# A change to a kernel

A Trainium2 kernel in raw Bass. Each change is traced through the code before it is run; then its result is given, and at the end why.

## The inputs

From the reference program:

~~~python
D_MODEL = 2048
BATCH = 1
SEQ = 256
DEPTH = 1
ATTN_WIDTH = D_MODEL // 2
ATTN_HEAD_DIM = 128
N_ATTN_HEADS = ATTN_WIDTH // ATTN_HEAD_DIM
SSM_WIDTH = D_MODEL - ATTN_WIDTH
SSM_HEAD_DIM = 64
N_SSM_HEADS = SSM_WIDTH // SSM_HEAD_DIM
N_SSM_GROUPS = 2
SSM_HEADS_PER_GROUP = N_SSM_HEADS // N_SSM_GROUPS
D_STATE = 128
SSM_CONV = 4
SSM_CHUNK = 256
SSM_CONV_CH = SSM_WIDTH + 2 * N_SSM_GROUPS * D_STATE
MOBA_BLOCK = 256
MOBA_TOPK = 3
MOBA_Q_CHUNK = 32
REL_BUCKETS = 32
REL_MAX_DIST = 128
FFN_DIM = 5632
FFN_CONV = 3
IN_COLS = 3 * ATTN_WIDTH + 2 * SSM_WIDTH + 2 * N_SSM_GROUPS * D_STATE + N_SSM_HEADS
EPS = 1e-6
GRID_W = 64
MEM_LEN = 256
NA_HEADS = 8
NA_HEAD_DIM = 128
NA_WIDTH = NA_HEADS * NA_HEAD_DIM
NA_ROWS_MAX = 8
NA_COLS = 16
MLA_HEADS = 8
MLA_Q_RANK = 512
MLA_KV_RANK = 256
MLA_NOPE_DIM = 128
MLA_ROPE_DIM = 64
MLA_V_DIM = 128
MLA_QK_DIM = MLA_NOPE_DIM + MLA_ROPE_DIM
MLA_WIDTH = MLA_HEADS * MLA_V_DIM
ROPE_THETA = 10000.0
Q_BLOCK = 128
X_HEADS = 4
def setup_inputs(seed=0):
    out = dict(first_inputs(seed))
    for name, value in second_inputs(seed + 1).items():
        if name != "x":
            out[name + "_2"] = value
    return out
def setup_inputs(seed=0):
    import zlib
    import numpy as np
    out = dict(_drawn_inputs(seed))
    spreads = {}
    factors = {'norm_mix_g': 2.761,
     'conv_ssm_b': 8.0,
     'd_skip': 4.111,
     'ssm_norm_g': 3.47,
     'norm_ffn_g': 3.278,
     'conv_ffn_b': 8.0,
     'ln_mix_2': 2.926,
     'q_norm_2': 8.0,
     'kv_norm_2': 4.916,
     'na_out_norm_2': 5.122,
     'mla_out_norm_2': 5.479,
     'ln_mem_2': 8.0,
     'mem_norm_2': 8.0,
     'ln_ffn_2': 5.037,
     'final_norm_2': 2.789}
    for name, (base, spread) in spreads.items():
        noise = np.random.default_rng([zlib.crc32(name.encode()), seed]).standard_normal(out[name].shape)
        drawn = base * np.exp(spread * noise) if base else spread * noise
        out[name] = __import__('jax').numpy.asarray(drawn.astype(out[name].dtype))
    for name, factor in factors.items():
        out[name] = (out[name] * factor).astype(out[name].dtype)
    return out
~~~

## The kernel

This version passes the check below. Parts that the changes do not touch are left out, as marked.

~~~python
from contextlib import ExitStack
import numpy as np
import concourse.bass as bass
from concourse import mybir
F32 = mybir.dt.float32
F32R = mybir.dt.float32r
I32 = mybir.dt.int32
ALU = mybir.AluOpType
ACT = mybir.ActivationFunctionType
AX_X = mybir.AxisListType.X
P = 128
D = 2048
S = 256
# ... lines 14 to 20 left out
SLOTS = 4
# ... lines 22 to 36 left out
H0 = {k: 2 * v for k, v in T0.items()}
# ... lines 38 to 40 left out
G0, _g = {}, 0
for _name, _n in GROUPS:
    G0[_name] = _g
# ... lines 44 to 97 left out
def block_program(nc, stream, ada, xT, memT, vecs, consts, onehot, relb, rpb_dram, out, rel_dram,
                  k_dram, v_dram):
    ctx = ExitStack()
    with ctx:
        def sb(name, shape, dt=F32):
            return ctx.enter_context(nc.sbuf_tensor(name, shape, dt))
        def sem(name):
            return ctx.enter_context(nc.semaphore(name))
        raw = sb("raw", [P, RAW, TILE])
# ... lines 107 to 114 stand in the diff
        vec = sb("vec", [P, NVEC])
        con = sb("con", [P, NCONST])
        ones = sb("ones", [P, P])
        mod = sb("mod", [P, 6, 16])
        small = sb("small", [P, 64])
        stage_v = sb("stage_v", [P, 1024])
        dts = sb("dts", [P, 12, 32])
# ... lines 122 to 135 left out
        sq = work[:, 0:2048].rearrange("p (r n) -> p r n", r=2)
        tmp = work[:, 2048:4096].rearrange("p (r n) -> p r n", r=2)
        bias = work[:, 0:1024].rearrange("p (r n) -> p r n", r=2)
        logit = work[:, 1024:2048].rearrange("p (r n) -> p r n", r=2)
        prob = work[:, 2048:3072].rearrange("p (r n) -> p r n", r=2)
        probT = work[:, 3072:4096].rearrange("p (r n) -> p r n", r=2)
        conv = work[:, 0:2048].rearrange("p (r c t) -> p r c t", r=2, t=S)
        mix_m = work[:, 768:1536].rearrange("p (r n) -> p r n", r=2)
        seg_in = work[:, 1536:2304].rearrange("p (r n) -> p r n", r=2)
        gram = work[:, 2304:3072].rearrange("p (g n) -> p g n", g=2)
        ps = ctx.enter_context(nc.psum_tensor("ps", [P, 8, 512], F32))
        tab_row = stage_v[0:8, 0:REL]
        def xtok(t, lo, n):
            half, at = lo // 512, lo % 512
            return stage_v[:, lo:lo + n] if t == 0 else v_r[:, half, 512 + at:512 + at + n]
        scratch = arena[:, 14336:15360]
        row_a, row_b, row_c = rstd[:, 0:S], rstd[:, S:2 * S], rstd[:, 2 * S:3 * S]
# ... lines 153 to 159 left out
        def over_chunks(row, n):
            return row.unsqueeze(1).broadcast_to([P, n, S])
# ... lines 162 to 183 left out
        half_used = sem("half_used")
        evac = [sem("evac0"), sem("evac1")]
# ... lines 186 to 209 left out
        rot_ready, rot_done = sem("rot_ready"), sem("rot_done")
        out_ready, s_out = sem("out_ready"), sem("s_out")
        sq2_ready, sq2_done = sem("sq2_ready"), sem("sq2_done")
        r_ready, r_summed, row_ready = sem("r_ready"), sem("r_summed"), sem("row_ready")
        tok_ps, tok_ready = sem("tok_ps"), sem("tok_ready")
# ... lines 215 to 220 stand in the diff
        def const(name, a=0, b=None):
            width = dict(CONST)[name]
# ... lines 223 to 228 stand in the diff
            return ps[:, 4 + 2 * c:6 + 2 * c, :].rearrange("p b (c t) -> p (b c) t", t=S)
        def ada_slot(i):
            if i < 2:
                return ada_ring[:, i]
            return arena[:, 8192 + 1024 * (i - 2):8192 + 1024 * (i - 1)]
        def head_out(u, chunks):
            if chunks == 1:
                return ps[:, 6 + u % 2:7 + u % 2, 0:S]
            return acc(u)[:, 0:chunks, :]
# ... lines 238 to 243 left out
        def _(sp):
            def stream_tile(t, first=False, i=None, step=4):
                if not first:
                    sp.wait_ge(lo_ready, 2 * t - 2 * RAW + 2 if i is None else i * 2 * step + (2 * t - 2 * RAW + 2))
                sp.dma_start(raw[:, t % RAW], stream[t if i is None else i * step + t])\
# ... lines 249 to 300 left out
            stream_tiles(165, T0["down"] + 6)
            stream_tiles(T0["down"] + 6, T0["win2"])
# ... lines 303 to 307 left out
            stream_tiles(T0["gu"] + 6, TILES)
# ... lines 309 to 313 left out
        def _(pool):
            pool.memset(ones[:, :], 1.0).then_inc(ones_ready, 1)
            def low_part(h, i=None):
                pool.wait_ge(hi_ready, h + 1 if i is None else i * 8 + (h + 1))
# ... lines 318 to 325 left out
        def _(act):
            def hi(h, base):
# ... lines 328 to 330 left out
                act.wait_ge(raw_landed[tile_slot], count if h is None else h * 2 + count)
                if h is not None or base >= SLOTS:
                    act.wait_ge(half_used, n - SLOTS + 1)
                act.copy(w_hi[:, base % 4],
                         raw[:, tile_slot, (base % 2) * HALF:(base % 2 + 1) * HALF]).then_inc(hi_ready, 1)
            def his(base, n, h=None):
                for i in range(n):
                    hi(h, base + i)
            def group_done(halves):
                act.wait_ge(half_used, halves)
# ... lines 341 to 350 left out
            def operand(name, q, at, free):
                k = tmp_before(name) + q
                act.wait_ge(tmp_ready, k + 1)
                act.wait_ge(half_used, free)
                act.copy(a_hi[:, at:at + 4, :], tmp_of(k)).then_inc(ah_ready, 1)
# ... lines 356 to 383 left out
            def copies(u):
                act.wait_ge(pt_ready, u + 1)
                act.copy(probT[:, u % 2, :], ps[:, 6 + u % 2, :]).then_inc(pt_copied, 1)
            def head_operand(u, queries, at, gain, free):
# ... lines 388 to 390 left out
                act.wait_ge(half_used, free)
                act.activation(a_hi[:, at, :], o, ACT.Copy, scale=gain).then_inc(ah_ready, 1)
# ... lines 393 to 414 left out
            def slice_out(n):
                if n:
                    act.wait_ge(ada_summed, n)
                for p in range(2):
                    act.wait_ge(ada_used, 32 * n + 31 + p)
                    act.copy(ada_acc[:, p * 1024:(p + 1) * 1024], ada_part(p)).then_inc(acc_out, 1)
# ... lines 421 to 484 left out
            def conv_silu(G, dst, par):
                act.wait_ge(evac[G % 2], G // 2 + 1)
                act.activation(dst, conv[:, par], ACT.Silu).then_inc(silu_ready, 1)
# ... lines 488 to 499 left out
            for j in range(2):
# ... lines 501 to 504 left out
                act.activation(z_r[:, 4 * j:4 * j + 4, :], acc(G), ACT.Silu).then_inc(evac[G % 2], 1)
# ... lines 506 to 511 left out
            def qkv_out(g):
                G = G0["qkv"] + g
                group_done(hq + 8 * g + 8)
                if g < 4:
                    act.copy(region(0, 16)[:, 4 * g:4 * g + 4, :], acc(G)).then_inc(evac[G % 2], 1)
                else:
                    j = g - 4
                    act.copy(v_r[:, :, 512 * j:512 * j + 512], acc_tok(G)).then_inc(evac[G % 2], 1)
            def mixs_high(q):
                act.wait_ge(y_scaled, q + 1)
                act.wait_ge(half_used, hq + 46 + 2 * q)
                act.copy(a_hi[:, 8 + 4 * q:12 + 4 * q, :], z_r[:, 4 * q:4 * q + 4, :]).then_inc(ah_ready, 1)
# ... lines 524 to 541 left out
            for tt in range(2):
                for hf in range(2):
                    act.wait_ge(xt_ready, 2 * tt + hf + 1)
                    act.copy(xtok(tt, hf * 512, 512), ps[:, 4 + 2 * tt + hf, :]).then_inc(xt_copied, 1)
# ... lines 546 to 576 left out
            def residual_ready(name):
                def wait(q):
                    if name in ("down", "down2") and q >= 2:
                        act.wait_ge(evac_b, 2 * (name == "down2") + q - 1)
# ... lines 581 to 584 left out
            ha, hu = H0["wa"], H0["up"]
# ... lines 586 to 597 left out
            for p in range(8):
                act.wait_ge(fs_ready, p + 1)
                act.wait_ge(half_used, hu)
                for j in range(2):
                    c = 2 * p + j
                    ins = act.activation(a_hi[:, c, :], ffn_pair(p)[:, j, :], ACT.Identity, bias=mod[:, 4, c:c + 1])
                ins.then_inc(fh_ready, 1)
            his(hu + 4, 4)
# ... lines 606 to 622 stand in the diff
            def down(name, between):
                base = H0[name]
                def hidden_there(n):
                    if name == "down":
                        act.wait_ge(hid_ready, 2 * n)
                    else:
                        for G in (G0["gu"] + 2 * n - 2, G0["gu"] + 2 * n - 1):
                            act.wait_ge(evac[G % 2], G // 2 + 1)
                for n in range(2):
                    hidden_there(n + 1)
                    act.wait_ge(half_used, base - 6 + 2 * n)
                    hidden_high(n)
                his(base + 4, 4)
                for n in range(2, 22):
                    if n <= 10:
                        hidden_there(n + 1)
                    act.wait_ge(half_used, base + 4 * (n - 1))
                    hidden_high(n)
                    his(base + 4 * n, 4)
                    between(n)
# ... lines 643 to 647 left out
            def fin_operand(q, free):
                residual_ready("down")(q)
# ... lines 650 to 690 left out
            def side(i):
# ... lines 692 to 694 left out
                if i == 2:
                    act.wait_ge(tmp_ready, t_qkv + 1)
                    act.wait_ge(half_used, hw2 + 58)
                    act.copy(a_hi[:, 8:12, :], ckv_r[:, 0:4, :]).then_inc(ah_ready, 1)
                if i == 3:
                    act.wait_ge(tmp_ready, t_qkv + 2)
                    act.wait_ge(half_used, hw2 + 59)
                    act.copy(a_hi[:, 12:14, :], ckv_r[:, 4:6, :]).then_inc(ah_ready, 1)
# ... lines 703 to 761 left out
            def copies_x(u):
                act.wait_ge(pt_ready, u + 1)
                act.copy(probT[:, u % 2, :], ps[:, 5, :]).then_inc(pt_copied, 1)
            def xo_high(q, src):
                act.wait_ge(half_used, hx + 26 + 2 * q)
                act.copy(a_hi[:, 4 * q:4 * q + 4, :], src).then_inc(ah_ready, 1)
            for x in range(4):
                h0 = hx + 8 * x + 8
# ... lines 770 to 776 left out
                his(h0 + 6, 2)
# ... lines 778 to 780 left out
                his(h0 + 8, 1)
                act.wait_ge(o_ready, u + 1)
                if x < 2:
                    act.copy(qx_r[:, 4 * x:4 * x + 4, :], x_out()).then_inc(o_evac, 1)
                else:
                    xo_high(x, x_out())
                his(h0 + 9, 2)
            ho, hg = H0["xo"], H0["gu"]
# ... lines 789 to 800 left out
            his(hg, 2)
            operand("lnffn", 2, 8, ho + 30)
            his(hg + 2, 2)
            ffn_gain(3)
            operand("lnffn", 3, 12, ho + 32)
            his(hg + 4, 2)
            square2(K0["lnffn"] + 2, res_quad(2))
            his(hg + 6, 1)
            square2(K0["lnffn"] + 3, res_quad(3))
            his(hg + 7, 5)
            def gate_silu(par, g, i=None):
# ... lines 812 to 826 stand in the diff
            def fin2_between(n):
                if n in (14, 17):
                    fin2_square((n - 14) // 3)
            down("down2", fin2_between)
            fin2_square(2)
            fin2_square(3)
        @block.tensor
        def _(pe):
            def wait_half(h, i=None, step=0):
                pe.wait_ge(lo_ready, h + 1 if i is None else i * step + (h + 1))
            def half_T(h, out4, c0, first, last, chunks=4, inc=True):
                for k in range(2):
                    for f in range(chunks):
                        w = slice(k * 512 + f * P, k * 512 + (f + 1) * P)
                        o = out4[:, f, :]
                        pe.matmul(o, w_hi[:, h % SLOTS, w], a_hi[:, c0 + k, :], start=first and k == 0 and f % 2 == 0,
                                  stop=False, skip_group_check=True)
                        pe.matmul(o, w_hi[:, h % SLOTS, w], a_lo[:, c0 + k, :], start=False, stop=False,
                                  skip_group_check=True)
# ... lines 846 to 851 stand in the diff
                        w = slice(k * 512, k * 512 + width)
                        a = slice(t * P, (t + 1) * P)
                        pe.matmul(out2[:, t, 0:width], a_hi[:, c0 + k, a], w_hi[:, h % SLOTS, w],
                                  start=first and k == 0, stop=False, skip_group_check=True)
                        pe.matmul(out2[:, t, 0:width], a_lo[:, c0 + k, a], w_hi[:, h % SLOTS, w],
                                  start=False, stop=False, skip_group_check=True)
                        mm = pe.matmul(out2[:, t, 0:width], a_hi[:, c0 + k, a], w_lo[:, h % SLOTS, w],
                                       start=False, stop=last and k == 1, skip_group_check=True)
                mm.then_inc(half_used, 1)
            def al_quad(k):
                pe.wait_ge(al_ready, k)
            def group(kind, G, h0, al=None, i=None, chunks=4):
                n = G // 2
                pe.wait_ge(evac[G % 2], n if i is None else i + n) if (i is not None or n) else None
                for s in range(8):
                    wait_half(h0 + s, i, 16)
                    if al is not None and s % 2 == 0:
                        al_quad(al + s // 2 + 1)
                    if kind == "T":
                        half_T(h0 + s, acc(G), 2 * s, s == 0, s == 7, chunks)
                    else:
                        half_N(h0 + s, acc_tok(G), 2 * s, s == 0, s == 7)
            def groups(kind, name, a, b, al=None):
                G, h = G0[name], H0[name]
                if al is not None:
                    group(kind, G + a, h + 8 * a, al)
                    a += 1
                if (b - a) // 2 >= 2:
                    n = (b - a) // 2
                    with pe.Fori(0, n) as i:
                        group(kind, G + a, h + 8 * a, i=i)
                        group(kind, G + a + 1, h + 8 * a + 8, i=i)
                    a += 2 * n
                for g in range(a, b):
                    group(kind, G + g, h + 8 * g)
            def half_of(kind, name, n, per=8, c0=0, al=None):
                g, s = n // per, n % per
                G, h = G0[name] + g, H0[name] + n
                if s == 0:
                    pe.wait_ge(evac[G % 2], G // 2)
                wait_half(h)
                if al is not None and s % 2 == 0:
                    al_quad(al + s // 2 + 1)
                if kind == "T":
                    half_T(h, acc(G), c0 + 2 * s, s == 0, s == per - 1)
                else:
                    half_N(h, acc_tok(G), c0 + 2 * s, s == 0, s == per - 1)
            def ada_sum(s, bank=7):
                if s < 3:
                    pe.wait_ge(acc_out, 2 * s + 2)
                else:
                    pe.wait_ge(ada_used, 32 * (s + 1))
                if s:
                    pe.wait_ge(mod_ready, s)
                for c in range(16):
                    mm = pe.matmul(ps[:, bank, c:c + 1], ada_acc[:, c * P:(c + 1) * P], ones[:, 0:1],
                                   start=True, stop=True, skip_group_check=True)
                mm.then_inc(ada_summed, 1)
            def row_sums(name, *sums_):
                pe.wait_ge(r_ready, NORM[name])
                for o, parts in sums_:
                    for k, r in enumerate(parts):
                        mm = pe.matmul(o, ones[:, :], r, start=k == 0, stop=k == len(parts) - 1,
                                       skip_group_check=True)
                mm.then_inc(r_summed, 1)
            def transposed(src, o):
                for t in range(2):
                    mm = pe.transpose(o[:, t * P:(t + 1) * P], src[:, t * P:(t + 1) * P], ident)
                mm.then_inc(tok_ps, 1)
# ... lines 921 to 944 left out
            groups("T", "xs", 0, 2, al=al_before("mix"))
# ... lines 946 to 949 left out
            for t in range(2):
                for k in range(16):
# ... lines 952 to 954 left out
                    pe.matmul(o, a_hi[:, k, a], w_hi[:, h % 4, w], start=k == 0, stop=False,
                              skip_group_check=True)
                    pe.matmul(o, a_lo[:, k, a], w_hi[:, h % 4, w], start=False, stop=False,
                              skip_group_check=True)
                    mm = pe.matmul(o, a_hi[:, k, a], w_lo[:, h % SLOTS, w], start=False, stop=k == 15,
                                   skip_group_check=True)
            mm.then_inc(half_used, 2)
            groups("T", "bz", 0, 3)
# ... lines 963 to 975 left out
            for t in range(2):
                for hf in range(2):
                    for c in range(4):
                        mm = pe.transpose(ps[:, 4 + 2 * t + hf, c * P:(c + 1) * P],
                                          xs_r[:, 4 * hf + c, t * P:(t + 1) * P], ident)
                    mm.then_inc(xt_ready, 1)
# ... lines 982 to 984 left out
            for g in range(2):
                pe.matmul(ps[:, 4 + g, 0:S], bc_r[:, g, 0:P], bc_r[:, 2 + g, :], start=True, stop=True,
                          skip_group_check=True)
                pe.matmul(ps[:, 4 + g, S:S + P], bc_r[:, g, P:S], bc_r[:, 2 + g, P:S], start=True,
                          stop=True, skip_group_check=True).then_inc(gram_ready, 1)
            tri, after = const("tri"), const("after")
            def segment(h):
# ... lines 992 to 999 left out
                pe.matmul(o[:, P:S], ones[:, :], r[:, S:S + P], start=False, stop=True,
                          skip_group_check=True)
                pe.matmul(o[:, S:S + P], after, r[:, S:S + P], start=True, stop=True,
                          skip_group_check=True).then_inc(seg_summed, 1)
            def state_out(h):
# ... lines 1005 to 1014 left out
                pe.matmul(o[:, P:S], xtok(1, h * 64, 64), m[:, S:S + P], start=False, stop=True,
                          skip_group_check=True).then_inc(y_ready, 1)
# ... lines 1017 to 1029 left out
            def scores(u):
# ... lines 1031 to 1037 left out
                for qt in range(2):
                    o = ps[:, 4 + u % 2, qt * S:(qt + 1) * S]
                    a = slice(qt * P, (qt + 1) * P)
                    if u < 16:
                        mm = pe.matmul(o, q_r[:, h, a], k_r[:, h, :], start=True, stop=True, skip_group_check=True)
                    else:
                        lo = 64 * (h % 2)
                        pe.matmul(o, qn_r[:, h, a], kn_r[:, h, :], start=True, stop=False, skip_group_check=True)
                        mm = pe.matmul(o, ckv_r[lo:lo + 64, h // 2, a], ckv_r[lo:lo + 64, 6, :], start=False,
                                       stop=True, skip_group_check=True)
                mm.then_inc(s_ready, 1)
# ... lines 1049 to 1051 left out
            def turn(u):
# ... lines 1053 to 1056 left out
                for kt in range(2):
                    for qt in range(2):
                        mm = pe.transpose(ps[:, 6 + u % 2, kt * S + qt * P:kt * S + (qt + 1) * P],
                                          prob[:, u % 2, qt * S + kt * P:qt * S + (kt + 1) * P], ident)
                mm.then_inc(pt_ready, 1)
            def values(u):
# ... lines 1063 to 1068 left out
                for kt in range(2):
                    mm = pe.matmul(o, v[:, kt, h * P:(h + 1) * P], probT[:, u % 2, kt * S:(kt + 1) * S],
                                   start=kt == 0, stop=kt == 1, skip_group_check=True)
                mm.then_inc(o_ready, 1)
# ... lines 1073 to 1091 left out
            for n in range(16):
                if n == 12:
                    pe.wait_ge(al_ready, moba_at(7) + 1)
                    ada_sum(4)
                if n < 4:
                    al_quad(moba_at(2 * n + 1) + 1)
                half_of("T", "wa", n, 4, 0)
            pe.wait_ge(row_ready, 2)
            pe.wait_ge(r_ready, NORM["ffn"])
            for k in range(3):
                pe.matmul(ps[:, 4, 0:S], ones[:, :], early(k), start=k == 0, stop=False, skip_group_check=True)
            for p in range(2):
                if p:
                    pe.wait_ge(sq2_ready, K0["ffn"] + 4)
                else:
                    pe.wait_ge(last_sq, 1)
                for j in range(2 * p, 2 * p + 2):
                    mm = pe.matmul(ps[:, 4, 0:S], ones[:, :], sq2(K0["ffn"] + 3)[:, j, :], start=False, stop=j == 3,
                                   skip_group_check=True)
# ... lines 1111 to 1120 stand in the diff
                def step(half, n, i, first, last):
                    par = n % 2
                    base_n = base + 4 * n
                    pe.wait_ge(hl_ready, hs0 + n + 1 if i is None else i * 2 + (hs0 + n + 1))
                    for s in range(4):
                        cg, kp = s // 2, s % 2
                        if first and kp == 0 and half == 0:
                            pe.wait_ge(evac[sets[cg]], (G + cg) // 2)
                        if first and s == 0 and half == 1:
                            pe.wait_ge(mod_ready, len(ADA_ORDER))
                        wait_half(base_n + s, i, 8)
                        half_T(base_n + s, outs[half][cg], par * 4 + 2 * kp, first and kp == 0,
                               last and kp == 1)
# ... lines 1134 to 1143 stand in the diff
                G, h = win2_group(g), H0["win2"] + n
                if s == 0:
                    pe.wait_ge(evac[G % 2], G // 2)
                wait_half(h)
                if g == 0 and s % 2 == 0:
                    al_quad(al_before("lnmix") + s // 2 + 1)
                c0 = (2 * s + 8) % 16
                if g < 6:
                    half_T(h, acc(G), c0, s == 0, s == 7, 3 if g == 1 else 4)
                else:
                    half_N(h, acc_tok(G), c0, s == 0, s == 7)
            def rotate(name, G, chunks):
                pe.wait_ge(evac[G % 2], G // 2)
                for j, c in enumerate(chunks):
                    mm = pe.matmul(acc(G)[:, j, :], const("rot"), ckv_r[:, c, :], start=True, stop=True,
                                   skip_group_check=True)
                mm.then_inc(rot_ready, 1)
# ... lines 1161 to 1167 left out
            transposed(row_a, ps[:, 7, 0:S])
# ... lines 1169 to 1251 left out
            def scores_x(u):
# ... lines 1253 to 1256 left out
                for qt in range(2):
                    for c in range(4):
                        mm = pe.matmul(ps[:, 4, qt * S:(qt + 1) * S], qx_r[:, 4 * x + c, qt * P:(qt + 1) * P],
                                       kx_r[:, 4 * x + c, :], start=c == 0, stop=c == 3, skip_group_check=True)
                mm.then_inc(s_ready, 1)
            def turn_x(u):
                pe.wait_ge(p_ready, u + 1)
                pe.wait_ge(pt_copied, u)
                for kt in range(2):
                    for qt in range(2):
                        mm = pe.transpose(ps[:, 5, kt * S + qt * P:kt * S + (qt + 1) * P],
                                          prob[:, u % 2, qt * S + kt * P:qt * S + (kt + 1) * P], ident)
                mm.then_inc(pt_ready, 1)
            def values_x(u):
# ... lines 1271 to 1276 left out
                for c in range(4):
                    for kt in range(2):
                        w = slice((4 * x + c) * P, (4 * x + c + 1) * P)
                        mm = pe.matmul(x_out()[:, c, :], vx_r[:, kt, w], probT[:, u % 2, kt * S:(kt + 1) * S],
                                       start=kt == 0, stop=kt == 1, skip_group_check=True)
                mm.then_inc(o_ready, 1)
# ... lines 1283 to 1287 left out
            for x in range(4):
                half, n0 = (xq_half, 8 * x + 8) if x < 3 else (xo_half, 0)
                half(n0)
                half(n0 + 1)
                scores_x(24 + x)
                for n in range(2, 5):
                    half(n0 + n)
                turn_x(24 + x)
                half(n0 + 5)
                if x < 3:
                    half(n0 + 6)
                values_x(24 + x)
                for n in range(7 if x < 3 else 6, 8):
                    half(n0 + n)
            for n in range(8, 32):
                xo_half(n)
            Gg = G0["gu"]
            for n in range(7):
# ... lines 1306 to 1312 stand in the diff
        def _(dve):
            linked = [0]
            def link(ins):
                linked[0] += 1
                ins.then_inc(dve_step, 1)
            def settle(extra=None):
                dve.wait_ge(dve_step, linked[0] if extra is None else extra + linked[0])
            def chunked(ap):
                return ap.rearrange("p (c t) -> p c t", t=S)
            def ada_row(n):
# ... lines 1323 to 1334 left out
                else:
                    dve.wait_ge(ada_used, n - 1)
                    ins = dve.scalar_tensor_tensor(out=a, in0=ada_slot(n % ring), scalar=ck, in1=a,
                                                   op0=ALU.mult, op1=ALU.add)
# ... lines 1339 to 1344 left out
            def ada_mod(s, bank=7):
                dve.wait_ge(ada_summed, s + 1)
                sl = ADA_ORDER[s]
                dve.tensor_tensor(mod[:, s, :], ps[:, bank, 0:16], col("b_ada", 16 * sl, 16), ALU.add)\
                   .then_inc(mod_ready, 1)
                dve.wait_ge(mod_ready, s + 1)
                if sl in (1, 4):
                    g = col("mix_g" if sl == 1 else "ffn_g", 0, 16)
                    dve.scalar_tensor_tensor(out=mod[:, s, :], in0=mod[:, s, :], scalar=1.0, in1=g,
                                             op0=ALU.add, op1=ALU.mult).then_inc(mod_scaled, 1)
                    dve.wait_ge(mod_scaled, 1 if sl == 1 else 2)
# ... lines 1356 to 1375 left out
            def add_up(k, dst, n=4):
                dve.wait_ge(sq2_ready, k + 1)
                dve.tensor_reduce(dst, sq2(k, n).rearrange("p c t -> p t c"), AX_X, ALU.add).then_inc(sq2_done, 1)
# ... lines 1379 to 1394 left out
            def out_rows(dst, G, row, halves, n=4):
                dve.wait_ge(half_used, halves)
                dve.tensor_tensor(dst, acc(G)[:, 0:n, :], over_chunks(row, n), ALU.mult).then_inc(evac[G % 2], 1)
# ... lines 1398 to 1440 left out
            def heads_sum(n, src, dst):
                dve.wait_ge(hsq_ready, n)
                dve.tensor_reduce(dst, src.rearrange("p c t -> p t c"), AX_X, ALU.add).then_inc(r_ready, 1)
            def residual(q, src, halves, signal, gate=None):
                dve.wait_ge(half_used, halves)
# ... lines 1446 to 1454 left out
            def down(name, hs0, residual_of, between):
                for n in range(22):
                    dve.wait_ge(hs_ready, hs0 + n + 1)
                    quad, a = n % 11, (n % 2) * 4
                    dve.tensor_tensor(a_lo[:, a:a + 4, :], hidden[:, 4 * quad:4 * quad + 4, :],
                                      a_hi[:, a:a + 4, :].bitcast(F32), ALU.subtract).then_inc(hl_ready, 1)
                    if n == 12:
                        for c in range(2):
                            G = G0[name] + c
                            residual_of(c, acc(G), H0[name] + 44, evac[G % 2], G // 2 + 1)
                    between(n)
                for c in range(2):
                    residual_of(2 + c, acc_b(c), H0[name] + 86 + 2 * c, evac_b, 2 * (name == "down2") + c + 1)
            def convolve(dst, src, w, b, taps, signal, extra=None):
                for c in range(4):
                    link(dve.tensor_scalar(dst[:, c, :], src[:, c, :], w(c, taps - 1), b(c), ALU.mult,
                                           ALU.add))
                for shift in range(1, taps):
                    settle(extra)
                    for c in range(4):
                        ins = dve.scalar_tensor_tensor(out=dst[:, c, shift:S], in0=src[:, c, 0:S - shift],
                                                       scalar=w(c, taps - 1 - shift),
                                                       in1=dst[:, c, shift:S], op0=ALU.mult, op1=ALU.add)
                        if shift < taps - 1:
                            link(ins)
                ins.then_inc(signal, 1)
            def conv_ssm(name, g, j, par):
                G = G0[name] + g
                dve.wait_ge(half_used, H0[name] + 8 * g + 8)
# ... lines 1484 to 1554 left out
            dve.wait_ge(half_used, H0["dt"] + 2)
# ... lines 1556 to 1675 left out
            def wa_out(q, a, b):
                G = G0["wa"] + q
                dve.wait_ge(half_used, ha + 4 * q + 4)
# ... lines 1679 to 1693 left out
            ada_mod(4)
# ... lines 1695 to 1703 left out
            root(v, ps[:, 4, S:2 * S], row_a)
            def ffn_scaled(p):
                for j in range(2):
                    c = 2 * p + j
                    ins = dve.scalar_tensor_tensor(out=ffn_pair(p)[:, j, :], in0=res[:, c, :], scalar=mod[:, 3, c:c + 1],
                                                   in1=row_a, op0=ALU.mult, op1=ALU.mult)
                ins.then_inc(fs_ready, 1)
            def ffn_low(p):
                dve.wait_ge(fh_ready, p + 1)
                for j in range(2):
                    c = 2 * p + j
                    ins = dve.scalar_tensor_tensor(out=a_lo[:, c, :], in0=ffn_pair(p)[:, j, :], scalar=mod[:, 4, c:c + 1],
                                                   in1=a_hi[:, c, :].bitcast(F32), op0=ALU.add, op1=ALU.subtract)
                ins.then_inc(fl_ready, 1)
            ffn_scaled(0)
            ffn_scaled(1)
            for p in range(8):
                ffn_low(p)
                if p < 6:
# ... lines 1723 to 1739 stand in the diff
                dve.wait_ge(silu_ready, base if i is None else i * 2 + base)
                o = hidden[:, 2 * g:2 * g + 2, :] if i is None else hidden[:, bass.ds(i * 4 + 2 * g, 2), :]
                dve.tensor_tensor(o, conv[:, g % 2, 0:2, :], conv[:, g % 2, 2:4, :], ALU.mult)\
                   .then_inc(hid_ready, 1)
            def last_slice_rows(i):
                for s in range(4):
# ... lines 1746 to 1749 left out
                    dve.scalar_tensor_tensor(out=a, in0=ada_slot(s % 2),
                                             scalar=small[:, bass.ds(i * 2 + (16 + s // 2), 1)], in1=a,
                                             op0=ALU.mult, op1=ALU.add).then_inc(ada_used, 1)
            dve.wait_ge(ada_summed, 5)
            link(dve.memset(ada_acc, 0.0))
            hu = H0["up"]
# ... lines 1756 to 1759 left out
            def up_turn(g0, i=None):
                for g in range(g0, g0 + 2):
                    up_conv(g, i, None if i is None else i * PER_TURN)
                    up_gate(g - 1, i)
            before = linked[0]
            with dve.Fori(0, 8) as i:
                last_slice_rows(i)
                up_turn(2, i)
            assert linked[0] - before == PER_TURN
            linked[0] = before + 8 * PER_TURN
# ... lines 1770 to 1776 stand in the diff
                link(dve.tensor_tensor(t, src, over_chunks(row, 4), ALU.mult))
                settle()
                dve.tensor_tensor(res_quad(q), res_quad(q), t, ALU.add).then_inc(signal, 1)
                dve.wait_ge(signal, count)
            def fin_low(q):
                low_of_ring("lnmix", q, (4 * q + 8) % 16)
            def fin_sums(q):
# ... lines 1784 to 1789 stand in the diff
            down("down", 0, lambda q, src, halves, signal, _: residual(q, src, halves, signal, 5), fin_between)
            fin_low(2)
            fin_low(3)
            fin_sums(2)
            fin_sums(3)
# ... lines 1795 to 1802 left out
            link(dve.tensor_scalar(v2, v2, EPS, None, ALU.add))
            settle()
            root(v2, u2, row_b)
            dve.tensor_tensor(row_a, row_b, row_c, ALU.mult).then_inc(row_ready, 1)
            dve.wait_ge(row_ready, 3)
            hw2 = H0["win2"]
            out_rows(ckv_r[:, 0:4, :], win2_group(0), row_a, hw2 + 8)
            dve.wait_ge(fg_ready, 4)
            for q in range(4):
                ins = dve.tensor_tensor(res_quad(q), res_quad(q), over_chunks(row_c, 4), ALU.mult)
            link(ins)
            out_rows(ckv_r[:, 4:7, :], win2_group(1), row_a, hw2 + 16, 3)
# ... lines 1815 to 1818 left out
            out_rows(q_r[:, 0:4, :], win2_group(2), row_a, hw2 + 24)
            def rotated(n, G, chunks, a, b):
# ... lines 1821 to 1823 left out
                link(dve.tensor_tensor(sc, acc(G)[:, 0:chunks, :], over_chunks(const("sin"), chunks), ALU.mult))
                link(dve.tensor_tensor(x, x, over_chunks(const("cos"), chunks), ALU.mult))
                settle()
                dve.tensor_tensor(x, x, sc, ALU.add).then_inc(rot_done, 1)
# ... lines 1828 to 1837 left out
            def out_tok(dst, G, i, halves):
                dve.wait_ge(half_used, halves)
# ... lines 1840 to 1932 left out
            for q in range(2):
                G = G0["xo"] + q
                residual(q, acc(G), ho + 8 * q + 8, evac[G % 2])
                add_up(K0["lnffn"] + q, part(q))
            G = G0["xo"] + 2
            residual(2, acc(G), ho + 24, evac[G % 2])
# ... lines 1939 to 1941 left out
            residual(3, acc(G), ho + 32, evac[G % 2])
            low_of_ring("lnffn", 3, 12)
            add_up(K0["lnffn"] + 2, part(2))
            add_up(K0["lnffn"] + 3, part(3))
            parts_ready(29)
# ... lines 1947 to 1972 stand in the diff
                    add_up(K0["fin2"] + q, part(q))
            down("down2", 22, lambda q, src, halves, signal, count: residual_row(q, src, halves, signal, count, row_a),
                 fin2_between)
            add_up(K0["fin2"] + 2, part(2))
            add_up(K0["fin2"] + 3, part(3))
# ... lines 1978 to 1997 left out
def _cols(v, width=P):
    return np.asarray(v).reshape(-1, width).T
# ... lines 2000 to 2002 left out
    after = (p[:, None] > p[None, :]).astype(np.float32)
# ... lines 2004 to 2025 left out
def _layout(a):
# ... lines 2027 to 2037 left out
    up = a["w_up"][0]
# ... lines 2039 to 2085 left out
~~~

## The check

Each version is built for the chip and then run in the instruction-level simulator with its race detector on. The run must end, and the outputs must be finite and agree with the reference within bounds. A version can fail by a data race, a semaphore race, a deadlock, NaN or inf, wrong values, a read of memory that it has not written, or a refusal by the build. The simulator fills memory that was never written with NaN and refuses most reads of bytes that still belong to an earlier tile.

## Change 1, to the kernel above

~~~diff
--- before.py
+++ after.py
@@ -107,8 +107,8 @@
         w_hi = sb("w_hi", [P, SLOTS, HALF], F32R)
         w_lo = sb("w_lo", [P, SLOTS, HALF], F32R)
         res = sb("res", [P, 16, S])
-        a_hi = sb("a_hi", [P, 16, S], F32R)
-        a_lo = sb("a_lo", [P, 16, S], F32R)
+        a_both = sb("a_both", [P, 2, 16, S], F32R)
+        a_hi, a_lo = a_both[:, 0], a_both[:, 1]
         arena = sb("arena", [P, 15 * 1024])
         work = sb("work", [P, 4096])
         rstd = sb("rstd", [P, 3 * S])
@@ -215,6 +215,7 @@
         last_res, last_sq = sem("last_res"), sem("last_sq")
         fs_ready, fh_ready, fl_ready = sem("fs_ready"), sem("fh_ready"), sem("fl_ready")
         xr_ready, mod_scaled = sem("xr_ready"), sem("mod_scaled")
+        lc_ready, two_added = sem("lc_ready"), sem("two_added")
         fg_ready, hsq_ready, gs_ready = sem("fg_ready"), sem("hsq_ready"), sem("gs_ready")
         def col(name, i=0, n=1):
             return vec[:, V0[name] + i:V0[name] + i + n]
@@ -223,6 +224,10 @@
             return con[:, C0[name] + a:C0[name] + (width if b is None else b)]
         def acc(G):
             return ps[:, 2 * (G % 2):2 * (G % 2) + 2, :].rearrange("p b (c t) -> p (b c) t", t=S)
+        def acc_two(g):
+            return ps[:, 4 * (g % 2):4 * (g % 2) + 4, :].rearrange("p c (a t) -> p c a t", t=S)
+        def low_sums(g):
+            return work[:, 2048 + g % 2 * 1024:3072 + g % 2 * 1024].rearrange("p (c t) -> p c t", t=S)
         def acc_tok(G):
             return ps[:, 2 * (G % 2):2 * (G % 2) + 2, :]
         def acc_b(c):
@@ -606,17 +611,28 @@
             def ffn_silu(par, G, i=None):
                 act.wait_ge(evac[G % 2], G // 2 + 1 if i is None else i + (G // 2 + 1))
                 act.activation(conv[:, par, 0:2, :], conv[:, par, 0:2, :], ACT.Silu).then_inc(silu_ready, 1)
+            def second_sums(name, g, i=None):
+                halves = H0[name] + 8 * g + 8
+                act.wait_ge(half_used, halves if i is None else i * 16 + halves)
+                taken = g - 1 if name == "up" else 22 + g - 3
+                if taken > 0:
+                    act.wait_ge(two_added, taken if i is None else i * 2 + taken)
+                act.copy(low_sums(g), acc_two(g)[:, :, 1, :]).then_inc(lc_ready, 1)
             his(H0["up"] + 8, 4)
+            second_sums("up", 0)
+            his(H0["up"] + 12, 2)
             ffn_silu(0, G0["up"])
-            his(H0["up"] + 12, 4)
+            his(H0["up"] + 14, 2)
             with act.Fori(0, 10) as i:
                 for p in range(2):
                     his(H0["up"] + 16 + 8 * p, 4, h=i * 16)
+                    second_sums("up", 1 + p, i)
+                    his(H0["up"] + 20 + 8 * p, 2, h=i * 16)
                     ffn_silu((1 + p) % 2, G0["up"] + 1 + p, i)
-                    his(H0["up"] + 20 + 8 * p, 4, h=i * 16)
-            his(H0["down"], 2)
+                    his(H0["up"] + 22 + 8 * p, 2, h=i * 16)
+            his(H0["down"], 4)
+            second_sums("up", 21)
             ffn_silu(1, G0["up"] + 21)
-            his(H0["down"] + 2, 2)
             def hidden_high(n):
                 quad, a = n % 11, (n % 2) * 4
                 act.copy(a_hi[:, a:a + 4, :], hidden[:, 4 * quad:4 * quad + 4, :]).then_inc(hs_ready, 1)
@@ -812,15 +828,25 @@
                 act.wait_ge(gs_ready, g + 1 if i is None else i * 2 + (g + 1))
                 act.activation(conv[:, par, 0:2, :], conv[:, par, 0:2, :], ACT.Silu).then_inc(silu_ready, 1)
             gate_silu(0, 0)
-            his(hg + 12, 4)
-            with act.Fori(0, 10) as i:
-                for p in range(2):
-                    his(hg + 16 + 8 * p, 4, h=i * 16)
-                    gate_silu((1 + p) % 2, 1 + p, i)
-                    his(hg + 20 + 8 * p, 4, h=i * 16)
-            his(H0["down2"], 2)
-            gate_silu(1, 21)
-            his(H0["down2"] + 2, 2)
+            his(hg + 12, 7)
+            gate_silu(1, 1)
+            his(hg + 19, 5)
+            def gate_two(g, i=None):
+                h = None if i is None else i * 16
+                his(hg + 8 * g + 8, 4, h=h)
+                second_sums("gu", g, i)
+                if g < 21:
+                    his(hg + 8 * g + 12, 2, h=h)
+                gate_silu(g % 2, g, i)
+                if g < 21:
+                    his(hg + 8 * g + 14, 2, h=h)
+            gate_two(2)
+            gate_two(3)
+            with act.Fori(0, 8) as i:
+                gate_two(4, i)
+                gate_two(5, i)
+            gate_two(20)
+            gate_two(21)
             def fin2_square(q):
                 residual_ready("down2")(q)
                 square2(K0["fin2"] + q, res_quad(q))
@@ -846,6 +872,23 @@
                         mm = pe.matmul(o, w_lo[:, h % SLOTS, w], a_hi[:, c0 + k, :], start=False,
                                        stop=last and k == 1, skip_group_check=True)
                 mm.then_inc(half_used, 1)
+            def half_two(h, g, c0, first, last):
+                for k in range(2):
+                    for f in range(4):
+                        w = slice(k * 512 + f * P, k * 512 + (f + 1) * P)
+                        o = acc_two(g)[:, f]
+                        pe.matmul(o, w_hi[:, h % SLOTS, w], a_both[:, :, c0 + k, :], start=first and k == 0,
+                                  stop=False, skip_group_check=True)
+                        mm = pe.matmul(o[:, 0, :], w_lo[:, h % SLOTS, w], a_hi[:, c0 + k, :], start=False,
+                                       stop=last and k == 1, skip_group_check=True)
+                mm.then_inc(half_used, 1)
+            def group_two(name, g, i=None):
+                G, h0 = G0[name] + g, H0[name] + 8 * g
+                n = G // 2
+                pe.wait_ge(evac[G % 2], n if i is None else i + n)
+                for s in range(8):
+                    wait_half(h0 + s, i, 16)
+                    half_two(h0 + s, g, 2 * s, s == 0, s == 7)
             def half_N(h, out2, c0, first, last, width=512):
                 for k in range(2):
                     for t in range(2):
@@ -1111,10 +1154,13 @@
             mm.then_inc(r_summed, 1)
             for n in range(8):
                 pe.wait_ge(fl_ready, n + 1)
-                half_of("T", "up", n)
-            groups("T", "up", 1, 22)
-            ada_sum(5)
-            def down(name, hs0):
+                wait_half(H0["up"] + n)
+                half_two(H0["up"] + n, 0, 2 * n, n == 0, n == 7)
+            group_two("up", 1)
+            with pe.Fori(0, 10) as i:
+                for g in range(2, 4):
+                    group_two("up", g, i)
+            def down(name, hs0, within=None):
                 G, base = G0[name], H0[name]
                 outs = [[acc(G), acc(G + 1)], [acc_b(0), acc_b(1)]]
                 sets = [G % 2, (G + 1) % 2]
@@ -1134,10 +1180,12 @@
                 for half in range(2):
                     n0 = 11 * half
                     step(half, n0, None, True, False)
+                    if within is not None and half == 0:
+                        within()
                     with pe.Fori(0, 5) as i:
                         step(half, n0 + 1, i, False, False)
                         step(half, n0 + 2, i, False, False)
-            down("down", 0)
+            down("down", 0, lambda: ada_sum(5))
             four, four2 = [part(k) for k in range(4)], [part2(k) for k in range(4)]
             def win2_half(n):
                 g, s = n // 8, n % 8
@@ -1306,7 +1354,13 @@
                 half_of("T", "gu", n, al=al_before("lnffn"))
             row_sums("lnffn", (ps[:, 4, 0:S], four))
             half_of("T", "gu", 7)
-            groups("T", "gu", 1, 22)
+            group("T", Gg + 1, H0["gu"] + 8)
+            pe.wait_ge(evac[(Gg + 1) % 2], (Gg + 1) // 2 + 1)
+            for g in range(2, 4):
+                group_two("gu", g)
+            with pe.Fori(0, 9) as i:
+                for g in range(4, 6):
+                    group_two("gu", g, i)
             down("down2", 22)
             row_sums("fin2", (ps[:, 0, 0:S], four))
         @block.vector
@@ -1723,17 +1777,21 @@
                     if p >= 2:
                         dve.wait_ge(fl_ready, p - 1)
                     ffn_scaled(p + 2)
+            def both_sums(g, n, i=None):
+                dve.wait_ge(lc_ready, n + 1 if i is None else i * 2 + (n + 1))
+                o = acc_two(g)[:, :, 0, :]
+                dve.tensor_tensor(o, o, low_sums(g), ALU.add).then_inc(two_added, 1)
+                dve.wait_ge(two_added, n + 1 if i is None else i * 2 + (n + 1))
             def up_conv(g, i=None, extra=None):
                 G = G0["up"] + g
-                base = H0["up"] + 8 * g + 8
-                dve.wait_ge(half_used, base if i is None else i * 16 + base)
+                both_sums(g, g, i)
                 if g >= 2:
                     dve.wait_ge(hid_ready, g - 1 if i is None else i * 2 + (g - 1))
                 def column(name, n, k):
                     if i is None:
                         return col(name, n)
                     return vec[:, bass.ds(i * k + (V0[name] + n), 1)]
-                convolve(conv[:, g % 2], acc(G), lambda c, t: column("cf_w", 12 * g + 3 * c + t, 24),
+                convolve(conv[:, g % 2], acc_two(g)[:, :, 0, :], lambda c, t: column("cf_w", 12 * g + 3 * c + t, 24),
                          lambda c: column("cf_b", 4 * g + c, 8), 3, evac[G % 2], extra)
             def up_gate(g, i=None):
                 base = 3 + g + 1
@@ -1770,7 +1828,6 @@
             up_turn(18)
             up_turn(20)
             up_gate(21)
-            ada_mod(5)
             def residual_row(q, src, halves, signal, count, row):
                 dve.wait_ge(half_used, halves)
                 t = scratch.rearrange("p (c t) -> p c t", t=S)
@@ -1784,6 +1841,8 @@
                 add_up(K0["lnmix"] + 2 * q, part(q))
                 add_up(K0["lnmix"] + 2 * q + 1, part2(q))
             def fin_between(n):
+                if n == 2:
+                    ada_mod(5)
                 if n in (15, 18):
                     fin_low((n - 15) // 3)
                     fin_sums((n - 15) // 3)
@@ -1947,26 +2006,29 @@
             means("lnffn", (v1, D))
             root(v1, u1, row_a)
             hg = H0["gu"]
+            def gu_sums(g):
+                return acc(G0["gu"] + g) if g < 2 else acc_two(g)[:, :, 0, :]
             def gate_rows(g, i=None):
-                G = G0["gu"] + g
-                halves = hg + 8 * g + 8
-                dve.wait_ge(half_used, halves if i is None else i * 16 + halves)
-                dve.tensor_tensor(conv[:, g % 2, 0:2, :], acc(G)[:, 0:2, :], over_chunks(row_a, 2), ALU.mult)\
+                if g < 2:
+                    dve.wait_ge(half_used, hg + 8 * g + 8)
+                else:
+                    both_sums(g, 22 + g - 2, i)
+                dve.tensor_tensor(conv[:, g % 2, 0:2, :], gu_sums(g)[:, 0:2, :], over_chunks(row_a, 2), ALU.mult)\
                    .then_inc(gs_ready, 1)
             def swiglu(g, i=None):
                 G, base = G0["gu"] + g, 25 + g + 1
                 dve.wait_ge(silu_ready, base if i is None else i * 2 + base)
                 o = hidden[:, 2 * g:2 * g + 2, :] if i is None else hidden[:, bass.ds(i * 4 + 2 * g, 2), :]
-                dve.tensor_tensor(o, acc(G)[:, 2:4, :], conv[:, g % 2, 0:2, :], ALU.mult)\
+                dve.tensor_tensor(o, gu_sums(g)[:, 2:4, :], conv[:, g % 2, 0:2, :], ALU.mult)\
                    .then_inc(evac[G % 2], 1)
             def gu_out(g, i=None):
                 gate_rows(g, i)
                 swiglu(g, i)
-            gu_out(0)
-            with dve.Fori(0, 10) as i:
-                for g in range(1, 3):
+            for g in range(4):
+                gu_out(g)
+            with dve.Fori(0, 9) as i:
+                for g in range(4, 6):
                     gu_out(g, i)
-            gu_out(21)
             def fin2_between(n):
                 if n in (15, 18):
                     q = (n - 15) // 3
~~~

### Trace

**1. The hunks.**
- `a_hi` and `a_lo` become views of `a_both` [P,2,16,256]. SBUF size is unchanged.
- New semaphores are `lc_ready` and `two_added`.
- `acc_two(g)` is banks 0-3 for even g and 4-7 for odd g. `low_sums(g)` is `work` 2048:3072 or 3072:4096.
- ACT: `second_sums`, with the `his` calls resplit in up and gu.
- PE: `half_two` and `group_two`. Up groups 0-21 and gu groups 2-21 use them. `ada_sum(5)` moves into down.
- DVE: `both_sums`. `up_conv`, `gate_rows` and `swiglu` read `acc_two`. `ada_mod(5)` moves to n == 2 of down.

**2. Operands and arithmetic.** The moving operand `a_both[:, :, c0 + k, :]` is [128,2,256], 512 columns. The Trainium skill's TensorE page allows 512 moving columns for every dtype. The output `acc_two(g)[:, f]` is 512 fp32, exactly one bank. Columns 0:256 collect w_hi·a_hi and, from the second matmul, w_lo·a_hi. Columns 256:512 collect w_hi·a_lo. These are the three products of `half_T`.

`start` is set at k == 0 of s == 0, once per f. Each f owns a bank, so no chunk clears another's bits, and the full-width first write sets every column's bit. Columns 256:512 never see `stop=True`; the PSUM page gives `last_mm` no effect, and the matmuls carry `skip_group_check=True`.

`both_sums` has one PSUM input and one SBUF input and writes fp32 to PSUM, which is legal for DVE. The ACT copy reads PSUM fp32.

**3. Up group 0 has lost its evac wait. Are banks 0-3 free?** The removed `half_of` waited `evac[G % 2], G // 2`. The banks were last filled by the four wa groups. Before up, PE waits `sq2_ready, K0["ffn"] + 4` and `last_sq, 1`, which signal squares of the finished residual. It then waits `fl_ready, 1`, raised by `ffn_low(0)`, which DVE issues after `wa_out`, `ada_mod(4)` and the root that uses bank 4. DVE is strict FIFO, and `fs_ready` and `fh_ready` lie between. `wa_out`'s tail is left out, but its result feeds the squares summed into `row_a`. Closed by `pe.wait_ge(fl_ready, n + 1)`.

Group 1 takes banks 4-7. Bank 4 (row sums) and bank 7 (`ada_mod(4)`) are read by DVE before `ffn_low`, and PE has passed `fl_ready` 8.

**4. Up on PE.** `group_two("up", g, i)` waits `evac[G % 2] >= G//2 + i`. For g=2, i=0 this is group 0 evacuated, and banks 0-3 are reused. For g=3, i=9 (group 21) it is group 19. Ten trips of two cover 2..21, and halves advance 16 per trip. The parity of G may differ from that of g, but the semaphore always stands for group g-2, the same banks.

**5. Up on ACT, by hand.** `his(up+8,4)` ends needing `half_used` up+8. `second_sums("up",0)` needs the same. Halves 12,13, silu 0, then 14,15. Trip 0: halves 16-19, `second_sums` 1 (half_used up+16), 20,21, silu 1, 22,23; halves 24-27, `second_sums` 2 (up+24), and so on. Trip 9 ends with half up+175. Then `his(H0["down"], 4)` needs group 21 done, which `second_sums` 21 needs as well. Four down halves are preloaded, as before.

Could silu 1 block? It needs evac of group 1: DVE `up_conv(1)` needs `lc_ready` 2, already issued ahead of it. No cycle. `up_conv(2)` needs `hid_ready` 1, from silu 0, also earlier. The lines preceding the DVE loop are left out in part; the loop starting at conv 2 and gate 1 implies convs 0, 1 and gate 0 before it.

**6. Is `low_sums` overwritten early?** For p=0, `taken = g - 1 = 0`, so `if taken > 0` drops the wait for every trip, not only the first. In trip 1 the copy is for group 3, into the buffer that add 1 reads. ACT's preceding instruction is silu of group 2, which waited for that group's evac. DVE raises it after `both_sums(2)`, and `both_sums(1)` had itself waited for `two_added` 2. The same holds in trip 9 (group 19 after silu 18). The missing wait is covered by `act.wait_ge(evac[G % 2], ...)` in `ffn_silu`. For p=1, `taken` = 1+2i is add g-2 finished: correct.

**7. First `low_sums` write against older users of `work` 2048:4096.** ACT waits half_used up+8, thus all eight `fl_ready`, so squares and `ffn_pair` reads are past. `conv` occupies only 0:2048. The placement of `ada_ring` and `ada_acc` is left out; attention uses the whole of `work` while ada rows run, so an overlap is unlikely. In down, ACT's later writes to `tmp` come after `hid_ready` waits covering add 21.

**8. DVE reads.** `both_sums` waits `lc_ready` g+1, and its copy waited for the PE. ACT and DVE are thus never in the same bank together; PE is in the other four. The in-place sum is followed by a wait on `two_added`, so convolve's reads see it. No `link` was added, so `PER_TURN` holds. Loop values: g=2 waits 3+2i, g=3 waits 4+2i; after eight trips `up_turn(18)` waits 19. Continuous.

**9. `ada_sum(5)` in down.** `step(0, 0)` at s == 2 waits for evac of group 21, which held bank 7; then the sums go into bank 7 while half 0 uses banks 0-3. DVE's n=2 needs `hs_ready` 3, whose ACT copy needs half_used base+4, met by step 0; `ada_mod(5)` then waits `ada_summed` 6. PE waits on nothing beyond `ada_used` 192 and `mod_ready` 5. Half 1 reaches bank 7 only after `mod_ready, len(ADA_ORDER)`. The first reader of the last slice is the residual at n == 12, after n == 2. `scratch` is also written only from n == 15. The body of `stream_tiles` is left out; its first call, up to `T0["down"] + 6`, streams six down tiles, and step 0 needs two.

**10. Gu.** Halves: 7-11, silu 0, 12-18, silu 1, 19-23, then `gate_two(2)` 24-27. Half 18 needs half_used hg+15, and silu 1 needs group 1 complete: halves up to 15, present. PE waits for group 1's evac before `group_two(2)`; that evac needs silu 1, which precedes half 20, the first needing half_used hg+17. No cycle. With groups 0 and 1 both evacuated, banks 0-3 are free. Group 3 in banks 4-7 comes after DVE's `means`, which read bank 4.

Counts: g=2 waits `two_added` 21 (up's add 20 done) and `lc_ready` 23. g=4 waits 23+2i, g=5 24+2i; g=20 waits 39 = 22+17, group 18 added. Silu bases 25+g+1 still match. PE and DVE each run 9 trips, ACT 8 plus two explicit; all reach 21. `gate_two(21)` loads halves hg+176..179, the four of down2, and skips the others.

**11. Down after up and gu.** Its half 0 in banks 0-3 waits at s == 0 for group 20, the even owner of all four banks. Half 1 uses 4-7, whose group 21 was awaited at s == 2. Both passes agree.

**12. Weighing.** No fault was found. The riskiest access is the odd-group ACT write to `low_sums` without its own wait, closed by the evac wait in the preceding silu; next is PE's first write to banks 0-3, closed by `fl_ready`. What remains is the left-out arena layout and SP waits. The forecast is a pass.

Verdict before the run: it passes the check (chance of passing: 84 in 100).

### Result

The version passed the check. It also gave the right result on a Trainium2 chip.

## Why change 1 passed

A near version deadlocked:

~~~text
DeadlockException: Deadlock detected!
simulate(): machine quiescent with 8 timeline(s) still parked — deadlock:
  Core 0: PE waits for DVE, DVE waits for PE.
  The program has branches, so an instruction said to be still to come may never run.
  Core 0: PE is stuck at I-9134 (EventSemaphore, just before kernel.py:866): hl_ready (Sem137) is 0 and must be >= 1. DVE I-17494 (TensorTensor, kernel.py:1511) would add 1, but comes 2 instructions after I-17491, where DVE is stuck; 43 more instructions would add to it.
[cut]
~~~

From that version to this one:

~~~diff
--- before.py
+++ after.py
@@ -832,18 +832,20 @@
             gate_silu(1, 1)
             his(hg + 19, 5)
-            for g in range(2, 4):
-                his(hg + 8 * g + 8, 4)
-                second_sums("gu", g)
-                his(hg + 8 * g + 12, 2)
-                gate_silu(g % 2, g)
-                his(hg + 8 * g + 14, 2)
-            with act.Fori(0, 9) as i:
-                for g in range(4, 6):
-                    n = 4 if g == 4 else 4
-                    his(hg + 8 * g + 8, n, h=i * 16)
-                    second_sums("gu", g, i)
-                    his(hg + 8 * g + 12, 2, h=i * 16)
-                    gate_silu(g % 2, g, i)
-                    his(hg + 8 * g + 14, 2, h=i * 16)
+            def gate_two(g, i=None):
+                h = None if i is None else i * 16
+                his(hg + 8 * g + 8, 4, h=h)
+                second_sums("gu", g, i)
+                if g < 21:
+                    his(hg + 8 * g + 12, 2, h=h)
+                gate_silu(g % 2, g, i)
+                if g < 21:
+                    his(hg + 8 * g + 14, 2, h=h)
+            gate_two(2)
+            gate_two(3)
+            with act.Fori(0, 8) as i:
+                gate_two(4, i)
+                gate_two(5, i)
+            gate_two(20)
+            gate_two(21)
             def fin2_square(q):
                 residual_ready("down2")(q)
@@ -1827,5 +1829,4 @@
             up_turn(20)
             up_gate(21)
-            ada_mod(5)
             def residual_row(q, src, halves, signal, count, row):
                 dve.wait_ge(half_used, halves)
@@ -1841,4 +1842,6 @@
                 add_up(K0["lnmix"] + 2 * q + 1, part2(q))
             def fin_between(n):
+                if n == 2:
+                    ada_mod(5)
                 if n in (15, 18):
                     fin_low((n - 15) // 3)
~~~

The easiest place to break is the moved last ada slice. PE now runs `ada_sum(5)` inside `down`, after `step(half, n0, None, True, False)`, and that step first waits for `hl_ready` 1. Only DVE's subtraction inside its own `down` raises `hl_ready`. DVE must therefore reach that subtraction before it waits for the sum. `if n == 2: ada_mod(5)` ensures this: DVE has issued the subtractions for n = 0, 1 and 2 before `dve.wait_ge(ada_summed, s + 1)` asks for 6. PE can then finish step 0 and supply it.

The near version kept `ada_mod(5)` before `down`. PE stops with `hl_ready` at 0, needing 1. The DVE TensorTensor I-17494 would add it but lies behind I-17491, where DVE is stuck. The 43 further additions plus this one make 44, the two `down` calls of 22, so the missing one is the very first. The wait at I-17491 is cut from the message; it is likely `ada_summed` >= 6. PE would give that only after its step, which closes the cycle "PE waits for DVE, DVE waits for PE".

The rule comes from the code and the message: a consumer's wait may not stand ahead of the signal its producer needs first. The full-bank `half_two` output and the unguarded `low_sums` write also hold, by one bank per `f` and by the silu's evac wait.

The trace in hindsight. The forecast was right. Step 9 decided it: it followed DVE to n = 2 and found `ada_summed` 6 reachable, though it did not name `hl_ready` 1, the wait that failed in the near version. Step 12 ranked `low_sums` as riskiest and left this order out.

Step 6 is false in "ACT's preceding instruction is silu of group 2": six `his` copies stand between that silu and the trip 1 copy, two after the silu and four before `second_sums`. The evac wait still covers the buffer.

Step 7's "an overlap is unlikely" is a guess on left-out layout. Steps 3 and 9 also lean on unseen lines: `wa_out`'s tail and the body of `stream_tiles`. The pass and the chip run settle these doubts for this program.

To carry over. When a cross-engine sum is moved into the middle of another phase, list what its producer waits for first in that phase, and check that the consumer's engine issues those signals before it waits for the sum.
